# A change to a kernel

A Trainium2 kernel in Tile. Each change is traced through the code before it is run; then its result is given, and at the end why.

## The inputs

From the reference program:

~~~python
D_MODEL = 1024
BATCH = 1
SEQ = 256
DEPTH = 1
DEC_BATCH = 1
DEC_SEQ = 256
PAST_LEN = 128
GRID_W = 64
N_MEM = 256
MLSTM_HEADS = 4
MLSTM_DH = D_MODEL // 8
MLSTM_W = MLSTM_HEADS * MLSTM_DH
MLSTM_CHUNK = 128
ATTN_DH = 128
ATTN_HEADS = D_MODEL // ATTN_DH
KV_HEADS = 2
ATTN_GROUP = ATTN_HEADS // KV_HEADS
ATTN_W = ATTN_HEADS * ATTN_DH
Q_BLOCK = 128
ROPE_AXIS_DIM = ATTN_DH // 2
ROPE_THETA = 10000.0
MEM_HEADS = 4
MEM_DH = 128
MEM_W = MEM_HEADS * MEM_DH
N_BRANCH = 3
D_FF = ((8 * D_MODEL // 3 + 127) // 128) * 128
CONV_W = 3
DEEPNORM_ALPHA = (2.0 * DEPTH) ** 0.25
DEEPNORM_BETA = (8.0 * DEPTH) ** -0.25
LN_EPS = 1e-5
IN_SPLITS = (MLSTM_W, MLSTM_W, MLSTM_W, MLSTM_W, 4 * MLSTM_HEADS,
             ATTN_W, KV_HEADS * ATTN_DH, KV_HEADS * ATTN_DH, MEM_W, N_BRANCH * D_MODEL)
IN_W = sum(IN_SPLITS)
kernel_name = "hybrid_mlstm_gqa_mem_encoder"
~~~

The reference program's inputs, by name, type and shape:

~~~text
x_prompt: float32 [1, 256, 1024]
x_sample: float32 [1, 256, 1024]
mem_prompt: float32 [1, 256, 1024]
mem_sample: float32 [1, 256, 1024]
ln_in_g: float32 [1024]
ln_in_b: float32 [1024]
w_in: float32 [1, 1024, 7184]
mlstm_gate_bias: float32 [1, 16]
mlstm_conv_w: float32 [1, 3, 1024]
mlstm_conv_b: float32 [1, 1024]
mlstm_norm_g: float32 [1, 512]
attn_q_norm_g: float32 [1, 128]
attn_k_norm_g: float32 [1, 128]
w_mem_kv: float32 [1, 1024, 1024]
w_branch_mlstm: float32 [1, 512, 1024]
w_branch_attn: float32 [1, 1024, 1024]
w_branch_mem: float32 [1, 512, 1024]
w_out: float32 [1, 1024, 1024]
ln1_g: float32 [1, 1024]
ln1_b: float32 [1, 1024]
w_ffn_up: float32 [1, 1024, 5632]
ffn_conv_w: float32 [1, 3, 5632]
ffn_conv_b: float32 [1, 5632]
w_ffn_down: float32 [1, 2816, 1024]
ln2_g: float32 [1, 1024]
ln2_b: float32 [1, 1024]
~~~

## The kernel

This version passes the check below. Parts that the changes do not touch are left out, as marked.

~~~python
import math
from collections import deque
from contextlib import ExitStack
import numpy as np
import concourse.bass as bass
import concourse.tile as tile
from concourse import mybir
from concourse.masks import make_identity
from concourse._compat import with_exitstack
F32 = mybir.dt.float32
F32R = mybir.dt.float32r
AF = mybir.ActivationFunctionType
ALU = mybir.AluOpType
AX = mybir.AxisListType
P = 128
D = 1024
KT = D // P
T = 256
NT = 512
NTT = NT // P
HM = 4
# ... lines 22 to 24 left out
DFF = 2816
NF = DFF // P
EPS = 1e-5
ALPHA = 2.0 ** 0.25
SCALE = DH ** -0.5
# ... lines 30 to 43 stand in the diff
        self.pd = pool("pd", 4, space=bass.MemoryType.PSUM)
        self.pa = pool("pa", 4, space=bass.MemoryType.PSUM)
        self.dram = pool("dram", 1, space=bass.MemoryType.DRAM)
        self.jobs = []
        self.side = deque()
    def a(self, name, dtype=F32):
        return self.acts.tile([P, 512], dtype, tag="a", name=name)
    def ps(self, name, dense=False):
        if dense:
            return self.pd.tile([P, 512], F32, tag="pd", name=name)
        return self.pa.tile([P, 512], F32, tag="pa", name=name)
    def sm(self, shape, tag, bufs=2):
        return self.small.tile(shape, F32, tag=tag, name=tag, bufs=bufs)
    def split(self, src, name, scale=None):
        nc = self.nc
        hi, lo = self.a(f"{name}h", F32R), self.a(f"{name}l", F32R)
        n = src.free_size()
        h, l = hi[:, :n], lo[:, :n]
        if scale is None:
            nc.scalar.copy(h, src)
            nc.vector.tensor_tensor(l, src, h.bitcast(F32), op=ALU.subtract)
        else:
            nc.scalar.activation(h, src, AF.Copy, scale=scale)
            nc.vector.scalar_tensor_tensor(
# ... lines 68 to 74 stand in the diff
        nc.sync.dma_start(
            raw[:, :n].rearrange("p (k c) -> p k c", k=nk),
            w[k0 * P : (k0 + nk) * P, c0 : c0 + ncol].rearrange("(k p) c -> p k c", p=P),
# ... lines 78 to 85 stand in the diff
            out, in_, self.mhalf.to_broadcast(list(in_.shape)), op=ALU.pow
        )
    def mm3(self, ps, lh, ll, rh, rl, first, last):
        mm = self.nc.tensor.matmul
        mm(ps, lh, rh, start=first, stop=False)
        mm(ps, lh, rl, start=False, stop=False)
        mm(ps, ll, rh, start=False, stop=last)
    def stat(self, chunk, sub, x, evac, name, k0=0):
        def run():
            wh, wl = chunk()
            ps = self.ps(name, dense=True)
            nk = wh.shape[1]
            c = slice(sub * P, sub * P + P)
            for k in range(nk):
                xh, xl = x[k0 + k]
                self.mm3(ps, wh[:, k, c], wl[:, k, c], xh, xl, k == 0, k == nk - 1)
# ... lines 102 to 129 stand in the diff
                    ts = slice(t * P, t * P + P)
                    for kk in range(2):
                        k = 2 * c + kk
                        xh, xl = x[k]
                        mm = self.nc.tensor.matmul
                        o = box[t][:, :ncol]
                        mm(o, xh[:, ts], wh[:, kk, :], start=(k == 0), stop=False)
                        mm(o, xh[:, ts], wl[:, kk, :], start=False, stop=False)
# ... lines 138 to 146 stand in the diff
    def add_flush(self):
        self.jobs.append((None, self.flush))
    def run_jobs(self):
# ... lines 150 to 165 stand in the diff
        make_identity(nc, self.ident)
        self.anti = cst.tile([P, P], F32, name="anti")
        nc.gpsimd.memset(self.anti, 0.0)
        nc.gpsimd.affine_select(
# ... lines 170 to 177 stand in the diff
        for sgn in (1, -1):
            m = cst.tile([P, P], F32, name=f"mask{sgn}")
            nc.gpsimd.memset(m, 0.0)
            nc.gpsimd.affine_select(
                out=m, in_=m, compare_op=ALU.is_ge, fill=NEG,
                base=0, pattern=[[sgn, P]], channel_multiplier=-sgn,
            )
            self.mask.append(m)
    def late_constants(self):
        nc, io, cst = self.nc, self.io, self.cst
        rows = self.a("rows")[:56, :].rearrange("p (j c) -> p j c", j=4)
        nc.vector.memset(rows, 0.0)
        for j in range(3):
            nc.sync.dma_start(rows[0:44, j, :], io["ffn_conv_w"][0, j].rearrange("(f p) -> f p", p=P))
            nc.sync.dma_start(rows[44:52, j, :], io["mlstm_conv_w"][0, j].rearrange("(f p) -> f p", p=P))
        nc.sync.dma_start(rows[0:44, 3, :], io["ffn_conv_b"][0].rearrange("(f p) -> f p", p=P))
        nc.sync.dma_start(rows[44:52, 3, :], io["mlstm_conv_b"][0].rearrange("(f p) -> f p", p=P))
        nc.sync.dma_start(rows[52:56, 0, :], io["mlstm_norm_g"][0].rearrange("(f p) -> f p", p=P))
        ps = self.ps("colp")
        for j in range(4):
            nc.tensor.transpose(ps[:, j * 56 : j * 56 + 56], rows[:, j, :], self.ident[:56, :56])
        self.col = cst.tile([P, 4, 56], F32, name="col")
# ... lines 200 to 207 left out
        for which, nm in (("q", "attn_q_norm_g"), ("k", "attn_k_norm_g")):
# ... lines 209 to 219 left out
    def gains(self, g, b):
        out = []
        for v in (g, b):
            v = v[0] if len(v.shape) == 2 else v
            t = [self.a("gain") for _ in range(2)]
            for h in range(2):
                self.nc.sync.dma_start(t[h], v[h * 512 : h * 512 + 512].partition_broadcast(P))
            out.append(t)
        return out
    def layer_norm(self, y, gb):
        nc = self.nc
        st = self.sm([P, 2, 6], "lnst")
        for h in range(2):
            nc.vector.bn_stats(st[:, h, :], y[h])
        mv = self.sm([P, 2], "lnmv")
        nc.vector.bn_aggr(mv, st.rearrange("p a b -> p (a b)"))
        r = self.sm([P, 2], "lnr")
        nc.vector.tensor_scalar(r[:, 0:1], mv[:, 1:2], EPS, None, op0=ALU.add)
        self.rsqrt(r[:, 1:2], r[:, 0:1])
        for h in range(2):
            nc.vector.scalar_tensor_tensor(
                y[h], y[h], mv[:, 0:1], gb[0][h], op0=ALU.subtract, op1=ALU.mult
            )
            nc.vector.scalar_tensor_tensor(
                y[h], y[h], r[:, 1:2], gb[1][h], op0=ALU.mult, op1=ALU.add
            )
    def transposed(self, rows, name):
        out = []
        for f in range(KT):
            ps = self.ps(f"{name}p{f}")
            for t in range(NTT):
                nc_in = rows[t][f // 4][:, (f % 4) * P : (f % 4) * P + P]
# ... lines 252 to 270 stand in the diff
        q, prob, probT, o = {}, {}, {}, {}
        def scores(h, g):
            ps = self.ps(f"sc{h}{g}")
            kh, kl = kparts(h)
            qh, ql = q[h]
            ks = slice(g * T, g * T + T)
            for qt in range(2):
                qs = slice(g * T + qt * P, g * T + qt * P + P)
                self.mm3(ps[:, qt * T : qt * T + T], qh[:, qs], ql[:, qs], kh[:, ks], kl[:, ks], True, True)
            s3 = ps.rearrange("p (a b) -> p a b", a=2)
            nm = self.sm([P, 2], "nmax", 4)
            nc.vector.tensor_reduce(nm, s3, axis=AX.X, op=ALU.max, negate=True)
            p = self.a("prob")
            rs = self.sm([P, 2], "rsum", 4)
            for qt in range(2):
                nc.scalar.activation(
                    p[:, qt * T : qt * T + T], s3[:, qt, :], AF.Exp,
                    bias=nm[:, qt : qt + 1], accum_out=rs[:, qt : qt + 1],
# ... lines 289 to 316 left out
        steps = []
        n = len(units)
        for i in range(-1, n + 2):
            def f(i=i):
                if i + 1 < n and units[i + 1][1] == 0:
                    q[units[i + 1][0]] = qparts(units[i + 1][0])
                if i >= 2:
                    values(*units[i - 2])
                if 0 <= i - 1 < n:
                    turn(*units[i - 1])
                if 0 <= i < n:
                    scores(*units[i])
# ... lines 329 to 331 left out
        def f(i, ps):
            nc = self.nc
            w = [self.col[:, j, 44 + i : 45 + i] for j in range(4)]
            y = self.a("mcv")
            self.conv(y, ps, w)
            th = self.a("mth")
            nc.scalar.activation(th, y, AF.Tanh, scale=0.5)
            o = self.a(f"mqk{i}")
            nc.vector.scalar_tensor_tensor(o, th, 1.0, y, op0=ALU.add, op1=ALU.mult)
            out[i] = o
        return f
    def conv(self, y, ps, w):
        nc = self.nc
        nc.scalar.activation(y, ps, AF.Identity, bias=w[3], scale=w[1])
        y3 = y.rearrange("p (g t) -> p g t", g=2)
        p3 = ps.rearrange("p (g t) -> p g t", g=2)
# ... lines 348 to 350 left out
        nc.vector.scalar_tensor_tensor(
            y3[:, :, 0 : T - 1], p3[:, :, 1:T], w[2], y3[:, :, 0 : T - 1], op0=ALU.mult, op1=ALU.add
        )
    def mlstm_inputs(self):
        nc = self.nc
        self.vx = []
        for t in range(NTT):
            v = self.vpool.tile([P, HM, DH + 1], F32, name=f"vx{t}")
            nc.gpsimd.memset(v[:, :, DH : DH + 1], 1.0)
            self.vx.append(v)
        self.oT = {}
        self.gates = {}
    def ev_vog(self, b):
        def f(t, ps):
            nc = self.nc
            vx = self.vx[t]
            if b == 0:
                nc.scalar.copy(vx[:, 0:3, 0:DH], ps[:, 0:384].rearrange("p (h d) -> p h d", h=3))
                return
            if b == 1:
                nc.scalar.copy(vx[:, 3, 0:DH], ps[:, 0:P])
                self.oT[t] = self.a(f"oT{t}")
# ... lines 373 to 380 stand in the diff
                    ps[:, 312 + 8 * d : 320 + 8 * d].rearrange("p (y h) -> p y h", y=2),
                    self.gbias[:, 8 * d : 8 * d + 8].rearrange("p (y h) -> p y h", y=2),
                    op=ALU.add,
                )
            self.gates[t] = g
        return f
    def mlstm_steps(self, qk, hT):
        nc = self.nc
# ... lines 389 to 410 stand in the diff
            nc.vector.scalar_tensor_tensor(lf, fp, 0.0, e, op0=ALU.min, op1=ALU.subtract)
            bl, c, cm = tile8("m_bl"), tile8("m_c"), tile8("m_cm")
            nc.vector.tensor_tensor_scan(bl, keep, lf, 0.0, op0=ALU.mult, op1=ALU.add)
            nc.vector.tensor_tensor(c, li, bl, op=ALU.subtract)
            nc.vector.tensor_tensor_scan(cm, drop, c, 0.0, op0=ALU.add, op1=ALU.max)
            v4 = lambda t: t.rearrange("p (g c i) -> p g c i", g=2, c=2)
            blv, cv, cmv = v4(bl), v4(c), v4(cm)
            cx = self.cst.tile([8, 2], F32, name="m_cx")
            mp = self.cst.tile([8, 2], F32, name="m_mp")
            nc.vector.tensor_scalar(cx, cmv[:, :, 0, P - 1], 0.0, None, op0=ALU.max)
            nc.vector.tensor_tensor(mp, blv[:, :, 0, P - 1], cx, op=ALU.add)
            M = tile8("m_M")
            Mv = v4(M)
            nc.vector.tensor_scalar(Mv[:, :, 0, :], cmv[:, :, 0, :], 0.0, None, op0=ALU.max)
            wt = tile8("m_wt")
            wv = v4(wt)
            for g in range(2):
                nc.vector.tensor_scalar(Mv[:, g, 1, :], cmv[:, g, 1, :], mp[:, g : g + 1], None, op0=ALU.max)
                nc.vector.tensor_scalar(wv[:, g, 0, :], cv[:, g, 0, :], cx[:, g : g + 1], None, op0=ALU.subtract)
                nc.vector.tensor_scalar(
                    wv[:, g, 1, :], Mv[:, g, 1, :], mp[:, g : g + 1], -1.0, op0=ALU.subtract, op1=ALU.mult
                )
            nc.scalar.activation(wt, wt, AF.Exp)
            fl, nM = tile8("m_fl"), e
            nc.vector.tensor_tensor(fl, bl, M, op=ALU.add)
            nc.scalar.activation(fl, fl, AF.Exp, scale=-1.0)
            nc.vector.tensor_scalar(nM, M, -1.0, None, op0=ALU.mult)
            ps = self.ps("colsT")
            for i, q in enumerate((c, wt, fl, nM)):
                for ch in range(4):
                    j = i * 4 + ch
                    nc.tensor.transpose(ps[:, j * 8 : j * 8 + 8], q[:, ch * P : ch * P + P], self.ident[:8, :8])
            cols = self.cst.tile([P, 4, 4, 8], F32, name="m_cols")
            nc.scalar.copy(cols.rearrange("p a b c -> p (a b c)"), ps[:, 0:128])
            ps2 = self.ps("colsB")
            flip = self.cst.tile([P, 16, 4], F32, name="m_flip")
            nc.vector.tensor_copy(flip, cols.rearrange("p a b c -> p (a b) c")[:, :, 4:8])
            nc.tensor.matmul(ps2[:, 0:64], self.anti, flip.rearrange("p a b -> p (a b)"), start=True, stop=True)
# ... lines 449 to 459 stand in the diff
                ps = self.ps(f"kn{t}")
                for h in range(HM):
                    nc.tensor.transpose(ps[:, h * P : h * P + P], qk[4 + h][:, t * P : t * P + P], self.ident)
                kw = self.a("kw")
                w = colq(1, d, t)
                for h in range(HM):
                    nc.vector.tensor_scalar(
                        kw[:, h * P : h * P + P], ps[:, h * P : h * P + P], w[:, h : h + 1], SCALE * 0.25,
                        op0=ALU.mult, op1=ALU.mult,
                    )
                C = self.vpool.tile([P, HM, DH + 1], F32, tag="C", name=f"C{g}{d}", bufs=2)
                for hp in range(2):
# ... lines 472 to 478 left out
                    nc.scalar.copy(
                        C[:, 2 * hp : 2 * hp + 2, :], pc[:, 0:258].rearrange("p (h d) -> p h d", h=2)
                    )
                S["C", g, d] = C
# ... lines 483 to 507 stand in the diff
                ps = self.ps(f"st{t}")
                for h in range(HM):
                    nc.tensor.matmul(
                        ps[:, h * P : h * P + P], qk[4 + h][:, t * P : t * P + P], qk[h][:, t * P : t * P + P],
                        start=True, stop=True,
                    )
                for d in range(2):
                    p = S["p", t, d]
                    nc.vector.scalar_tensor_tensor(p, ps, SCALE * 0.25, p, op0=ALU.mult, op1=ALU.mult)
            return f
        def out(t, h):
            g, c = t // 2, t % 2
            ds = 0 if c == 1 else 1
            def f():
                ps = self.ps(f"num{t}{h}")
                for d in range(2):
                    nc.tensor.matmul(
                        ps[:, d * 129 : d * 129 + 129], S["p", t, d][:, h * P : h * P + P], self.vx[t][:, h, :],
                        start=True, stop=True,
                    )
                nc.tensor.matmul(
                    ps[:, 258:387], qk[h][:, t * P : t * P + P], S["C", g, ds][:, h, :], start=True, stop=True
# ... lines 530 to 542 left out
                hs = S["h", t][:, h * P : h * P + P]
# ... lines 544 to 548 left out
        def norm(t):
            def f():
                hm = S["h", t]
                mv = self.sm([P, HM, 2], "hmv")
                for h in range(HM):
                    st = self.sm([P, 6], "hst", 4)
                    nc.vector.bn_stats(st, hm[:, h * P : h * P + P])
                    nc.vector.bn_aggr(mv[:, h, :], st)
                r = self.sm([P, HM], "hr")
                nc.vector.tensor_scalar(r, mv[:, :, 1], EPS, None, op0=ALU.add)
                self.rsqrt(r, r)
                for h in range(HM):
                    nc.vector.tensor_scalar(
                        hm[:, h * P : h * P + P], hm[:, h * P : h * P + P], mv[:, h, 0:1], r[:, h : h + 1],
                        op0=ALU.subtract, op1=ALU.mult,
                    )
                nc.vector.scalar_tensor_tensor(hm, self.oT[t], 1.0, hm, op0=ALU.add, op1=ALU.mult)
            return f
        def turn(h):
            def f():
                ps = self.ps(f"hmT{h}")
                for t in range(NTT):
                    nc.tensor.transpose(
                        ps[:, t * P : t * P + P], S["h", t][:, h * P : h * P + P], self.ident
# ... lines 573 to 584 stand in the diff
        def f(t, ps):
            nc = self.nc
            x = self.a("rx")
            nc.scalar.copy(x, ps)
            for col, nh, which, sink, (mul, add) in parts:
                n = nh * P
                xs = x[:, col : col + n]
                if which is None:
                    sink(t, xs)
                    continue
                def step(xs=xs, n=n, nh=nh, which=which, sink=sink, mul=mul, add=add):
                    x3 = xs.rearrange("p (h d) -> p h d", h=nh)
                    t1 = self.a("rt1")
                    t2 = self.a("rt2")
                    nc.scalar.activation(t1[:, :n], xs, AF.Square)
                    ss = self.sm([P, 4], "rss", 3)
                    nc.vector.tensor_reduce(
                        ss[:, :nh], t1[:, :n].rearrange("p (h d) -> p h d", h=nh), axis=AX.X, op=ALU.add
                    )
                    nc.vector.tensor_scalar(ss[:, :nh], ss[:, :nh], mul, add, op0=ALU.mult, op1=ALU.add)
                    self.rsqrt(ss[:, :nh], ss[:, :nh])
                    tb = self.rope[which][:, t % 2]
                    nc.vector.tensor_tensor(
                        t1[:, :n].rearrange("p (h d) -> p h d", h=nh), x3,
                        tb[:, 0, :].unsqueeze(1).to_broadcast([P, nh, P]), op=ALU.mult,
                    )
                    for s in range(2):
                        pick = lambda z, s: z.rearrange("p (h x s d) -> p h x s d", h=nh, x=2, s=2)[:, :, :, s, :]
                        tbs = tb[:, 1, :].rearrange("p (x s d) -> p x s d", x=2, s=2)[:, :, s, :]
                        nc.vector.tensor_tensor(
                            pick(t2[:, :n], s), pick(xs, 1 - s),
                            tbs.unsqueeze(1).to_broadcast([P, nh, 2, 32]), op=ALU.mult,
                        )
                    nc.vector.tensor_tensor(t1[:, :n], t1[:, :n], t2[:, :n], op=ALU.add)
                    for h in range(nh):
                        nc.vector.tensor_scalar(
                            t2[:, h * P : h * P + P], t1[:, h * P : h * P + P], ss[:, h : h + 1], None, op0=ALU.mult
                        )
                    sink(t, t2)
                self.side.append(step)
        return f
    def build(self):
# ... lines 627 to 660 stand in the diff
        def cross():
            self.side.extend(
                self.attend(
                    range(HC), lambda h: qcT.pop(h), lambda h: kcT[h],
                    lambda h, g, kt: [z[:, h * P : h * P + P] for z in vc[2 * g + kt]], hcT,
                )
            )
        self.add(cross)
# ... lines 669 to 674 left out
        def turned(key, h, name):
            ps = self.ps(f"rT{key}{h}")
            for t in range(NTT):
                nc.tensor.transpose(ps[:, t * P : t * P + P], qrot[key, t][:, h * P : h * P + P], self.ident)
            return self.split(ps, name)
        def v_sink(t, r):
            if t % 2 == 0:
                va[t // 2] = [self.a(f"va{t // 2}", F32R) for _ in range(2)]
            hi, lo = [z[:, (t % 2) * T : (t % 2) * T + T] for z in va[t // 2]]
# ... lines 684 to 709 left out
        def ev_branch(first, last):
            def f(i, ps):
                s = sig[i]
                if first:
                    merged[i] = self.a(f"mg{i}")
                    nc.vector.scalar_tensor_tensor(merged[i], s, 1.0, ps, op0=ALU.add, op1=ALU.mult)
                    return
                nc.vector.scalar_tensor_tensor(s, s, 1.0, ps, op0=ALU.add, op1=ALU.mult)
                nc.vector.tensor_tensor(merged[i], merged[i], s, op=ALU.add)
                if last:
                    merged[i] = self.split(merged[i], f"mgs{i}")
            return f
        def branch(n, w, hT, nk, first, last, name):
            a, b = [], []
            keep, self.jobs = self.jobs, a
            self.add_stat(w_in, C_G + n * D, KT, xT, ev_gate, f"g{name}")
            self.jobs = b
            self.add_stat(w, 0, KT, [LazyPair(hT, i) for i in range(nk)], ev_branch(first, last), f"b{name}")
            self.jobs = keep
            for p, q in zip(a, b):
                self.jobs += [p, q]
        branch(2, io["w_branch_mem"][0], hcT, HC, True, False, "c")
        qk = {}
        self.add(self.mlstm_inputs)
        self.add_stat(w_in, C_QK, 8, xT, self.ev_conv_silu(qk), "qk")
        for b, (c0, n) in enumerate(((C_V, 384), (C_V + 384, 328), (C_V + 712, 328))):
            self.add_nat(w_in, c0, n, xT, self.ev_vog(b), f"vog{b}")
        self.add_flush()
        self.add(lambda: self.side.extend(self.mlstm_steps(qk, hmT)))
        branch(1, io["w_branch_attn"][0], haT, HA, False, False, "a")
# ... lines 740 to 746 stand in the diff
        def load_y():
            for t in range(NTT):
                y[t] = []
                for h in range(2):
                    r = self.a(f"y{t}{h}")
                    nc.sync.dma_start(r, xd[t, h])
                    y[t].append(r)
            y["gb"] = self.gains(io["ln1_g"], io["ln1_b"])
        def residual(t, h, ps):
            nc.vector.scalar_tensor_tensor(y[t][h], y[t][h], ALPHA, ps, op0=ALU.mult, op1=ALU.add)
# ... lines 757 to 773 stand in the diff
                    mm(ps, xh[:, ts], wl[:, k % 2, :], start=False, stop=False)
# ... lines 775 to 782 stand in the diff
            def ev(i, ps):
                w = [self.col[:, j, which * NF + f : which * NF + f + 1] for j in range(4)]
                u = self.a("up")
                self.conv(u, ps, w)
                if which == 0:
                    nc.scalar.activation(u, u, AF.Gelu_apprx_tanh)
                    up[f] = u
                    return
                hf[f] = self.a(f"hf{f}")
# ... lines 792 to 798 stand in the diff
        acc = {}
        hs = {}
# ... lines 801 to 806 stand in the diff
            mm = nc.tensor.matmul
            mm(o, xh[:, ts], wh[:, 0, cs], start=(f == 0), stop=False)
            mm(o, xh[:, ts], wl[:, 0, cs], start=False, stop=False)
            mm(o, xl[:, ts], wh[:, 0, cs], start=False, stop=(f == NF - 1))
        dn = [self.chunk(w_dn, f, 1, 0, D) for f in range(NF)]
        def down(f):
            def run():
                if f == 0:
# ... lines 815 to 833 stand in the diff
                        down_mm(f, t, half, *parts[f])
                for half in range(2):
                    residual(t, half, acc[t, half])
                self.layer_norm(y[t], gb2)
                dst = io["out"][t // 2]
                for half in range(2):
                    nc.sync.dma_start(
# ... lines 841 to 850 stand in the diff
    def __iter__(self):
        return iter(self.d[self.i])
class LazyItem(LazyPair):
    pass
@with_exitstack
def encoder(ctx: ExitStack, tc: tile.TileContext, io):
    Encoder(ctx, tc, io).build()
_INS = [
    "x_prompt", "x_sample", "mem_prompt", "mem_sample", "ln_in_g", "ln_in_b", "w_in",
# ... lines 860 to 863 left out
def _rope_table():
    t = np.arange(T)
    inv = (10000.0 ** (-np.arange(0, 64, 2, dtype=np.float64) / 64)).astype(np.float32)
    out = np.zeros((T, 2, DH), np.float32)
    for axis, pos in enumerate((t // 64, t % 64)):
# ... lines 869 to 874 left out
def kernel(**inputs):
# ... lines 876 to 880 left out
    io = {
# ... lines 882 to 891 left out
~~~

## The check

Each version is built for the chip and then run in the instruction-level simulator with its race detector on. The run must end, and the outputs must be finite and agree with the reference within bounds. A version can fail by a data race, a semaphore race, a deadlock, NaN or inf, wrong values, a read of memory that it has not written, or a refusal by the build. The simulator fills memory that was never written with NaN and refuses most reads of bytes that still belong to an earlier tile. Tile gives a tile its slot at its first write; tiles of one tag take their slots in the order in which the code first writes them, while other ready work may be reordered; a deadlock over slots is found when the kernel is built.

## Change 1, to the kernel above

~~~diff
--- before.py
+++ after.py
@@ -30,14 +30,16 @@
 NEG = -1.0e30
 C_QK, C_V, C_QA, C_KV, C_QC, C_G = 0, 1024, 2064, 3088, 3600, 4112
 LOOKAHEAD = 3
-NA = 58
+NW = 6
+NA = 62
+EARLY = 2
 class Encoder:
     def __init__(self, ctx, tc, io):
         self.tc, self.nc, self.io = tc, tc.nc, io
         pool = lambda name, bufs, **kw: ctx.enter_context(tc.tile_pool(name=name, bufs=bufs, **kw))
         self.cst = pool("cst", 1)
-        self.wraw = pool("wraw", 4)
-        self.whl = pool("whl", 5)
+        self.wraw = pool("wraw", 3)
+        self.whl = pool("whl", NW)
         self.acts = pool("acts", NA)
         self.vpool = pool("vpool", 1)
         self.small = pool("small", 2)
@@ -68,7 +70,7 @@
                 l, src, scale, h.bitcast(F32), op0=ALU.mult, op1=ALU.subtract
             )
         return hi, lo
-    def prep(self, w, k0, nk, c0, ncol):
+    def prep(self, w, k0, nk, c0, ncol, pieces=1):
         nc = self.nc
         n = nk * ncol
         raw = self.wraw.tile([P, 1024], F32, tag="raw", name="raw")
@@ -78,8 +80,10 @@
         )
         hi = self.whl.tile([P, 1024], F32R, tag="hi", name="whi")
         lo = self.whl.tile([P, 1024], F32R, tag="lo", name="wlo")
-        nc.scalar.copy(hi[:, :n], raw[:, :n])
-        nc.vector.tensor_tensor(lo[:, :n], raw[:, :n], hi[:, :n].bitcast(F32), op=ALU.subtract)
+        for i in range(pieces):
+            s = slice(i * n // pieces, (i + 1) * n // pieces)
+            nc.scalar.copy(hi[:, s], raw[:, s])
+            nc.vector.tensor_tensor(lo[:, s], raw[:, s], hi[:, s].bitcast(F32), op=ALU.subtract)
         return [t[:, :n].rearrange("p (k c) -> p k c", k=nk) for t in (hi, lo)]
     def rsqrt(self, out, in_):
         self.nc.gpsimd.tensor_tensor(
@@ -102,28 +106,21 @@
             evac(ps)
         return run
     def chunk(self, *args):
-        box = []
-        def make():
-            if not box:
-                box.append(self.prep(*args))
-        def get():
-            make()
-            return box[0]
-        return make, get
+        return Chunk(self, args)
     def add_stat(self, w, c0, ntile, x, evac, name):
         nk = len(x)
         per = max(1, 1024 // (nk * P))
         for i in range(ntile):
             if i % per == 0:
-                make, get = self.chunk(w, 0, nk, c0 + i * P, per * P)
-            self.jobs.append((make, self.stat(get, i % per, x, lambda p, i=i: evac(i, p), f"{name}{i}")))
+                ch = self.chunk(w, 0, nk, c0 + i * P, per * P)
+            self.jobs.append(([ch], self.stat(ch.get, i % per, x, lambda p, i=i: evac(i, p), f"{name}{i}")))
     def add_nat(self, w, c0, ncol, x, evac, name):
         nk = len(x)
         box = {}
         for c in range(nk // 2):
-            make, get = self.chunk(w, 2 * c, 2, c0, ncol)
-            def run(c=c, get=get):
-                wh, wl = get()
+            ch = self.chunk(w, 2 * c, 2, c0, ncol)
+            def run(c=c, ch=ch):
+                wh, wl = ch.get()
                 for t in range(NTT):
                     if c == 0:
                         box[t] = self.ps(f"{name}{t}", dense=True)
@@ -138,9 +135,9 @@
                         mm(o, xl[:, ts], wh[:, kk, :], start=False, stop=(k == nk - 1))
                     if c == nk // 2 - 1:
                         evac(t, box[t])
-            self.jobs.append((make, run))
+            self.jobs.append(([ch], run))
     def add(self, fn):
-        self.jobs.append((lambda: None, fn))
+        self.jobs.append(([], fn))
     def flush(self):
         while self.side:
             self.side.popleft()()
@@ -150,16 +147,27 @@
         jobs = self.jobs
         nxt = 0
         flushes = [i for i, j in enumerate(jobs) if j[0] is None] + [len(jobs)]
-        for i, (make, run) in enumerate(jobs):
+        last = {}
+        for i, (chunks, _) in enumerate(jobs):
+            for c in chunks or ():
+                last[id(c)] = i
+        live = lambda i: sum(1 for c in made if last[id(c)] >= i)
+        made = []
+        for i, (chunks, run) in enumerate(jobs):
             while nxt < len(jobs) and nxt <= i + LOOKAHEAD:
-                if jobs[nxt][0] is not None:
-                    jobs[nxt][0]()
+                new = [c for c in jobs[nxt][0] or () if c not in made]
+                if nxt > i and live(i) + len(new) > NW:
+                    break
+                for c in new:
+                    c.get()
+                    made.append(c)
                 nxt += 1
             run()
             left = next(f for f in flushes if f >= i) - i
             for _ in range(-(-len(self.side) // max(1, left))):
                 if self.side:
                     self.side.popleft()()
+        self.jobs = []
     def constants(self):
         nc, io, cst = self.nc, self.io, self.cst
         self.ident = cst.tile([P, P], F32, name="ident")
@@ -170,8 +178,6 @@
             out=self.anti, in_=self.anti, compare_op=ALU.not_equal, fill=1.0,
             base=-(P - 1), pattern=[[1, P]], channel_multiplier=1,
         )
-        self.ones = cst.tile([P, P], F32, name="ones")
-        nc.vector.memset(self.ones, 1.0)
         self.mhalf = cst.tile([P, 1], F32, name="mhalf")
         nc.vector.memset(self.mhalf, -0.5)
         self.mask = []
@@ -252,19 +258,33 @@
                 self.nc.tensor.transpose(ps[:, t * P : t * P + P], nc_in, self.ident)
             out.append(self.split(ps, f"{name}{f}"))
         return out
-    def load_rows(self, a, b, name):
-        rows = []
-        for t in range(NTT):
-            src = (a if t < 2 else b)[0]
-            r = []
-            for h in range(2):
-                x = self.a(f"{name}{t}{h}")
-                self.nc.sync.dma_start(
-                    x, src[(t % 2) * P : (t % 2) * P + P, h * 512 : h * 512 + 512]
-                )
-                r.append(x)
-            rows.append(r)
-        return rows
+    def load_row(self, pair, t, name):
+        r = []
+        for h in range(2):
+            x = self.a(f"{name}{t}{h}")
+            self.nc.sync.dma_start(
+                x, pair[t // 2][0, (t % 2) * P : (t % 2) * P + P, h * 512 : h * 512 + 512]
+            )
+            r.append(x)
+        return r
+    def turn_part(self, rows, ts, out, name):
+        nc = self.nc
+        n = len(ts) * P
+        per = 512 // n
+        cs = slice(ts[0] * P, ts[0] * P + n)
+        for f0 in range(0, KT, per):
+            ps = self.ps(f"{name}p{f0}")
+            for j in range(per):
+                f = f0 + j
+                for i, t in enumerate(ts):
+                    src = rows[t][f // 4][:, (f % 4) * P : (f % 4) * P + P]
+                    nc.tensor.transpose(ps[:, j * n + i * P : j * n + i * P + P], src, self.ident)
+            for j in range(per):
+                if f0 + j not in out:
+                    out[f0 + j] = (self.a(f"{name}{f0 + j}h", F32R), self.a(f"{name}{f0 + j}l", F32R))
+                hi, lo = [z[:, cs] for z in out[f0 + j]]
+                nc.scalar.copy(hi, ps[:, j * n : j * n + n])
+                nc.vector.tensor_tensor(lo, ps[:, j * n : j * n + n], hi.bitcast(F32), op=ALU.subtract)
     def attend(self, heads, qparts, kparts, v, hT):
         nc = self.nc
         units = [(h, g) for h in heads for g in range(2)]
@@ -373,8 +393,10 @@
                 nc.scalar.activation(self.oT[t][:, 0:200], ps[:, P:328], AF.Tanh, scale=0.5)
                 return
             nc.scalar.activation(self.oT[t][:, 200:512], ps[:, 0:312], AF.Tanh, scale=0.5)
-            g = self.cst.tile([P, 2, 2, 8], F32, name=f"gate{t}")
-            nc.gpsimd.memset(g, 0.0)
+            if t == 0:
+                self.gt = self.a("gates")
+                nc.gpsimd.memset(self.gt, 0.0)
+            g = self.gt[:, t * P : t * P + P].rearrange("p (d y h) -> p d y h", d=2, y=2)
             for d in range(2):
                 nc.vector.tensor_tensor(
                     g[:, d, :, 4 * d : 4 * d + 4],
@@ -389,22 +411,22 @@
         steps = []
         S = {}
         def rows():
-            r = []
-            for y in range(2):
-                ps = self.ps(f"rows{y}")
-                for g in range(2):
-                    for c in range(2):
-                        o = ps[0:8, (2 * g + c) * P : (2 * g + c + 1) * P]
-                        nc.tensor.matmul(o, self.gates[2 * g + c][:, 0, y, :], self.ident, start=True, stop=False)
-                        nc.tensor.matmul(o, self.gates[2 * g + 1 - c][:, 1, y, :], self.anti, start=False, stop=True)
-                r.append(ps[0:8, :])
-            li, fp = r
+            ps = self.ps("rows")
+            for g in range(2):
+                for c in range(2):
+                    o = ps[0:64, (2 * g + c) * P : (2 * g + c + 1) * P]
+                    fwd = self.gates[2 * g + c][:, 0].rearrange("p y h -> p (y h)")
+                    bwd = self.gates[2 * g + 1 - c][:, 1].rearrange("p y h -> p (y h)")
+                    nc.tensor.matmul(o, fwd, self.ident, start=True, stop=False)
+                    nc.tensor.matmul(o, bwd, self.anti, start=False, stop=True)
+            li = ps[0:8, :]
             tile8 = lambda n: self.a(n)[0:8, :]
             keep, drop = tile8("m_keep"), tile8("m_drop")
             for z, bulk, head in ((keep, 1.0, 0.0), (drop, 0.0, NEG)):
                 nc.gpsimd.memset(z, bulk)
                 nc.gpsimd.memset(z.rearrange("p (a b) -> p a b", a=4)[:, :, 0:1], head)
-            e, lf = tile8("m_e"), tile8("m_lf")
+            fp, e, lf = tile8("m_fp"), tile8("m_e"), tile8("m_lf")
+            nc.scalar.copy(fp, ps[32:40, :])
             nc.scalar.activation(e, fp, AF.Abs)
             nc.scalar.activation(e, e, AF.Exp, scale=-1.0)
             nc.scalar.activation(e, e, AF.Ln, bias=1.0)
@@ -449,11 +471,29 @@
             bcols = self.cst.tile([P, 4, 4, 4], F32, name="m_bcols")
             nc.scalar.copy(bcols.rearrange("p a b c -> p (a b c)"), ps2[:, 0:64])
             S["cols"], S["bcols"] = cols, bcols
+            nat = self.cst.tile([P, 4, 2, 4], F32, name="m_nat")
+            for t in range(NTT):
+                for d in range(2):
+                    nc.gpsimd.tensor_copy(nat[:, t, d, :], colq(3, d, t))
+            S["nat"] = nat
         def colq(q, d, t):
             if d == 0:
                 return S["cols"][:, q, t, 0:4]
             return S["bcols"][:, q, t ^ 1, :]
-        steps.append(rows)
+        def spread():
+            ps = self.ps("natT")
+            nc.tensor.transpose(ps[0:32, 0:P], S["nat"].rearrange("p a b c -> p (a b c)"), self.ident)
+            r = self.cst.tile([32, P], F32, name="m_natT")
+            nc.scalar.copy(r, ps[0:32, 0:P])
+            md = self.dram.tile([NTT, 2, 512], F32, name="md")
+            nc.sync.dma_start(md.rearrange("a b (h c) -> (a b h) c", h=HM), r)
+            S["md"] = md
+            load(0)
+        def load(t):
+            for d in range(2):
+                p = S["p", t, d] = self.a("pw")
+                nc.sync.dma_start(p, S["md"][t, d].partition_broadcast(P))
+        steps += [rows, spread]
         def state(g, d):
             t = 2 * g + d
             def f():
@@ -483,25 +523,16 @@
             return f
         def weights(t, d):
             def f():
-                dg = self.a("diag")
-                nm = colq(3, d, t)
-                for h in range(HM):
-                    nc.vector.tensor_scalar(
-                        dg[:, h * P : h * P + P], self.ident, nm[:, h : h + 1], None, op0=ALU.mult
-                    )
-                ps = self.ps(f"mb{t}{d}")
-                nc.tensor.matmul(ps, self.ones, dg, start=True, stop=True)
-                p = self.a("pw")
-                nc.vector.tensor_tensor(
-                    p.rearrange("p (h t) -> p h t", h=HM), ps.rearrange("p (h t) -> p h t", h=HM),
-                    self.mask[d].unsqueeze(1).to_broadcast([P, HM, P]), op=ALU.add,
+                p = S["p", t, d]
+                p3 = p.rearrange("p (h t) -> p h t", h=HM)
+                nc.gpsimd.tensor_tensor(
+                    p3, p3, self.mask[d].unsqueeze(1).to_broadcast([P, HM, P]), op=ALU.add
                 )
                 cc = colq(0, d, t)
                 for h in range(HM):
                     nc.scalar.activation(
                         p[:, h * P : h * P + P], p[:, h * P : h * P + P], AF.Exp, bias=cc[:, h : h + 1]
                     )
-                S["p", t, d] = p
             return f
         def qkt(t):
             def f():
@@ -573,12 +604,15 @@
                     )
                 hT[h] = self.split(ps, f"hm{h}", scale=self.ng[:, h : h + 1])
             return f
-        for g in range(2):
-            steps += [state(g, 0), state(g, 1)]
-            for t in (2 * g, 2 * g + 1):
+        steps += [state(g, d) for g in range(2) for d in range(2)]
+        for t in range(NTT + 1):
+            if t < NTT:
                 steps += [weights(t, 0), weights(t, 1), qkt(t)]
-                steps += [out(t, h) for h in range(HM)]
-                steps.append(norm(t))
+                if t + 1 < NTT:
+                    steps.append(lambda t=t: load(t + 1))
+            if t > 0:
+                steps += [out(t - 1, h) for h in range(HM)]
+                steps.append(norm(t - 1))
         steps += [turn(h) for h in range(HM)]
         return steps
     def ev_rope(self, parts, eps_scale):
@@ -627,34 +661,73 @@
         nc, io = self.nc, self.io
         w_in, w_kv = io["w_in"][0], io["w_mem_kv"][0]
         self.constants()
-        mem = self.load_rows(io["mem_prompt"], io["mem_sample"], "mem")
-        first = [self.chunk(w_kv, 0, KT, i * P, P) for i in range(2)]
-        x = self.load_rows(io["x_prompt"], io["x_sample"], "x")
-        gb = self.gains(io["ln_in_g"], io["ln_in_b"])
-        memT = self.transposed(mem, "mT")
+        mems = (io["mem_prompt"], io["mem_sample"])
+        mem, memT, vchunk, vps = {}, {}, [], {}
+        def v_chunk():
+            vchunk.append(self.prep(w_kv, 2 * len(vchunk), 2, 512, 512, 2))
+        def v_part(t, cs):
+            if t not in vps:
+                vps[t] = self.ps(f"vc{t}", dense=True)
+            ts = slice(t * P, t * P + P)
+            for k in [2 * c + kk for c in cs for kk in range(2)]:
+                (xh, xl), (wh, wl) = memT[k], [z[:, k % 2, :] for z in vchunk[k // 2]]
+                mm = nc.tensor.matmul
+                mm(vps[t], xh[:, ts], wh, start=(k == 0), stop=False)
+                mm(vps[t], xh[:, ts], wl, start=False, stop=False)
+                mm(vps[t], xl[:, ts], wh, start=False, stop=(k == KT - 1))
+            if cs[-1] == 3:
+                vc[t] = self.split(vps[t], f"vc{t}")
         kcT, vc = {}, {}
+        mem[0] = self.load_row(mems, 0, "mem")
+        v_chunk()
+        self.turn_part(mem, [0], memT, "mT0")
+        v_chunk()
+        mem[1] = self.load_row(mems, 1, "mem")
+        v_part(0, [0])
+        v_part(0, [1])
+        v_chunk()
+        self.turn_part(mem, [1], memT, "mT1")
+        v_part(1, [0, 1])
+        v_chunk()
+        mem[2] = self.load_row(mems, 2, "mem")
+        v_part(0, [2, 3])
+        v_part(1, [2, 3])
+        mem[3] = self.load_row(mems, 3, "mem")
+        self.turn_part(mem, [2], memT, "mT2")
+        v_part(2, [0, 1, 2, 3])
+        self.turn_part(mem, [3], memT, "mT3")
+        v_part(3, [0, 1, 2, 3])
+        mem.clear()
+        memT = [memT[k] for k in range(KT)]
         def ev_split(out, name, scale=None):
             def f(i, ps):
                 out[i] = self.split(ps, f"{name}{i}", scale)
             return f
-        xT = []
+        xs = (io["x_prompt"], io["x_sample"])
+        x, xT = {}, {}
         xd = self.dram.tile([NTT, 2, P, 512], F32, name="xd")
         def x_norm(t):
-            def f():
-                self.layer_norm(x[t], gb)
-                for h in range(2):
-                    nc.sync.dma_start(xd[t, h], x[t][h])
-            return f
+            self.layer_norm(x[t], gb)
+            for h in range(2):
+                nc.sync.dma_start(xd[t, h], x[t][h])
         self.add_stat(w_kv, 0, HC, memT, ev_split(kcT, "kcT"), "kc")
-        self.add_nat(w_kv, 512, 512, memT, ev_split(vc, "vc"), "vc")
-        self.side.extend(x_norm(t) for t in range(NTT))
+        for i, ((ch,), _) in enumerate(self.jobs[:3]):
+            ch.get()
+            x[i] = self.load_row(xs, i, "x")
+            if i == 0:
+                gb = self.gains(io["ln_in_g"], io["ln_in_b"])
+        x[3] = self.load_row(xs, 3, "x")
+        norms = [(0,), (1, 2), (3,), ()]
+        for i, (_, run) in enumerate(self.jobs):
+            for t in norms[i]:
+                x_norm(t)
+            if i == 3:
+                self.turn_part(x, range(NTT), xT, "xT")
+            run()
+        self.jobs = []
+        x.clear()
+        xT = [xT[k] for k in range(KT)]
         self.side.append(self.late_constants)
-        def x_turn():
-            xT.extend(self.transposed(x, "xT"))
-        self.side.append(x_turn)
-        self.add_flush()
-        self.run_jobs()
-        self.jobs = []
         qcT = {}
         hcT, haT, hmT = {}, {}, {}
         self.add_stat(w_in, C_QC, HC, xT, ev_split(qcT, "qcT", SCALE), "qc")
@@ -740,7 +813,6 @@
         self.add_flush()
         branch(0, io["w_branch_mlstm"][0], hmT, HM, False, True, "m")
         self.run_jobs()
-        self.jobs = []
         w_out = io["w_out"][0]
         mT = [merged[i] for i in range(KT)]
         y = {}
@@ -757,17 +829,14 @@
         self.add(load_y)
         self.add_nat(w_out, 0, 512, mT, lambda t, ps: residual(t, 0, ps), "o0")
         half = [self.chunk(w_out, 2 * c, 2, 512, 512) for c in range(4)]
-        for c in range(4):
-            self.jobs.append((half[c][0], (lambda: None) if c < 3 else None))
         w_up = io["w_ffn_up"][0]
-        x2T = []
-        def second_half():
-            parts = [g() for _, g in half]
-            for t in range(NTT):
+        x2T = {}
+        def second_half(t):
+            def f():
                 ps = self.ps(f"o1{t}", dense=True)
                 ts = slice(t * P, t * P + P)
                 for k in range(KT):
-                    wh, wl = parts[k // 2]
+                    wh, wl = half[k // 2].get()
                     xh, xl = mT[k]
                     mm = nc.tensor.matmul
                     mm(ps, xh[:, ts], wh[:, k % 2, :], start=(k == 0), stop=False)
@@ -775,8 +844,11 @@
                     mm(ps, xl[:, ts], wh[:, k % 2, :], start=False, stop=(k == KT - 1))
                 residual(t, 1, ps)
                 self.layer_norm(y[t], y["gb"])
-            x2T.extend(self.transposed([y[t] for t in range(NTT)], "x2T"))
-        self.jobs[-1] = (half[3][0], second_half)
+                if t == 2:
+                    self.turn_part(y, [0, 1], x2T, "x2T")
+            return f
+        for c in range(4):
+            self.jobs.append((half, second_half(c)))
         hf = {}
         up = {}
         def ev_up(f, which):
@@ -792,7 +864,28 @@
                 nc.vector.tensor_tensor(hf[f], up[f], u, op=ALU.mult)
             return ev
         xs = [LazyItem(x2T, k) for k in range(KT)]
-        for f in range(NF):
+        early = [(f, which) for f in range(EARLY) for which in range(2)]
+        eps = {}
+        for g in range(2):
+            for f, which in early:
+                if g == 0:
+                    eps[f, which, "w"] = self.chunk(w_up, 0, KT, which * DFF + f * P, P)
+                ch = eps[f, which, "w"]
+                def run(g=g, f=f, which=which, ch=ch):
+                    if g == 0:
+                        eps[f, which] = self.ps(f"ue{f}{which}", dense=True)
+                    elif (f, which) == early[0]:
+                        self.turn_part(y, [2, 3], x2T, "x2T")
+                    ps = eps[f, which]
+                    wh, wl = ch.get()
+                    gs = slice(g * T, g * T + T)
+                    for k in range(KT):
+                        xh, xl = x2T[k]
+                        self.mm3(ps[:, gs], wh[:, k], wl[:, k], xh[:, gs], xl[:, gs], k == 0, k == KT - 1)
+                    if g == 1:
+                        ev_up(f, which)(0, ps)
+                self.jobs.append(([ch], run))
+        for f in range(EARLY, NF):
             self.add_stat(w_up, f * P, 1, xs, ev_up(f, 0), f"ua{f}")
             self.add_stat(w_up, DFF + f * P, 1, xs, ev_up(f, 1), f"ub{f}")
         w_dn = io["w_ffn_down"][0]
@@ -801,6 +894,8 @@
         z = {}
         TAIL = 4
         def down_mm(f, t, half, wh, wl):
+            if f not in hs:
+                hs[f] = self.split(hf[f], f"hs{f}")
             xh, xl = hs[f]
             ts, cs = slice(t * P, t * P + P), slice(half * 512, half * 512 + 512)
             o = acc[t, half]
@@ -815,19 +910,14 @@
                     for t in range(NTT):
                         for half in range(2):
                             acc[t, half] = self.ps(f"dn{t}{half}", dense=(t >= 2))
-                wh, wl = dn[f][1]()
+                wh, wl = dn[f].get()
                 for t in range(NTT):
                     for half in range(2):
                         down_mm(f, t, half, wh, wl)
             return run
-        def down_prep(f):
-            def make():
-                dn[f][0]()
-                hs[f] = self.split(hf[f], f"hs{f}")
-            return make
         def tail():
             gb2 = self.gains(io["ln2_g"], io["ln2_b"])
-            parts = {f: dn[f][1]() for f in range(NF - TAIL, NF)}
+            parts = {f: dn[f].get() for f in range(NF - TAIL, NF)}
             for t in range(NTT):
                 for half in range(2):
                     for f in range(NF - TAIL, NF):
@@ -841,10 +931,16 @@
                         dst[0, (t % 2) * P : (t % 2) * P + P, half * 512 : half * 512 + 512], y[t][half]
                     )
         for f in range(NF - TAIL):
-            self.jobs.append((down_prep(f), down(f)))
-        for f in range(NF - TAIL, NF):
-            self.jobs.append((down_prep(f), tail if f == NF - 1 else (lambda: None)))
+            self.jobs.append(([dn[f]], down(f)))
+        self.jobs.append((dn[NF - TAIL :], tail))
         self.run_jobs()
+class Chunk:
+    def __init__(self, enc, args):
+        self.enc, self.args, self.parts = enc, args, None
+    def get(self):
+        if self.parts is None:
+            self.parts = self.enc.prep(*self.args)
+        return self.parts
 class LazyPair:
     def __init__(self, d, i):
         self.d, self.i = d, i
~~~

### Trace

1. The diff, hunk by hunk.
 - Constants and pools: `NW = 6`, `NA` 58 to 62, `wraw` 4 to 3, `whl` 5 to 6.
 - `prep`: splits its hi/lo writes into `pieces`.
 - `chunk`, `add_stat`, `add_nat`, `run_jobs`: `Chunk` objects, and a cap of `NW` live chunks.
 - `constants`: `ones` is removed.
 - `load_row`, `turn_part`: replace `load_rows`, and transpose by row subset into `pa` banks.
 - `ev_vog`: one `gates` tile of tag `a` replaces four `cst` tiles.
 - `rows`: one PSUM tile of 64 rows; new `m_fp`, `m_nat`.
 - `spread`, `load`: -M goes through DRAM tile `md` and returns by broadcast.
 - `weights`: the mask add moves to GpSimd; the matmul with `ones` goes.
 - Step list: all four `state` steps first, `out` one chunk behind.
 - `build`: memory V projection by row, x rows by job, `second_half` per row, early up-projection, lazy `hs`, tail chunks.

2. `run_jobs`, `whl` slots. Around w_out, job 0 is `load_y`, jobs 1 to 4 are o0, jobs 5 to 8 share `half`. At i=2, live is 3 and 4 are new, so 7 > 6 breaks. At i=3, live is 2 and 2+4=6, so all four are prepared. At i=6 the first early chunk gives 5, at i=7 the second gives 6, and at i=8 a third would be 7, so it breaks. At i=9 `half` is dead and early chunks 3 and 4 fit. A forced prep (`nxt == i`) comes only at i=0, when no other chunk is live. The live count never exceeds the 6 slots.

3. Opening. `v_chunk` evaluates `2 * len(vchunk)` as 0, 2, 4, 6. `v_part(0, [0])` reads k=0,1 from `vchunk[0]`, columns 0:128 of `memT`, written by `turn_part(mem, [0], ...)`. `v_part(1, [0, 1])` follows the transposition of row 1. Each `vps[t]` owns one `pd` bank, with `start` only at k=0, and four banks are used. The kc chunks make seven `whl` tiles, but the V chunks' last reader `v_part(3, ...)` stands earlier. These close.

4. `rows`, shapes. `self.gt[:, t*P:t*P+P]` as (d y h) with d=y=2 has h=32, so `[:, 0]` merged is 64 columns and the output is `ps[0:64]`. Row y=1 begins at partition 32, matching `ps[32:40]`. The memset at t=0 covers the padding. `fp` is copied to SBUF partitions 0:8 before its readers. Closed.

5. `spread` and `load`. `nat` row order (t, d, h) transposes to 32 rows; `md` viewed `(a b h) c` has uniform stride 128, so `md[t, d]` holds -M by head and token. The broadcast gives the same values as the matmul of ones with the diagonal. `S["p", t, d]` is set by `load(t)` before `weights(t, ...)`: t=0 in `spread`, t+1 after `qkt(t)`. The GpSimd add touches SBUF only, as the Trainium skill's PSUM page requires. Tile tracks the write of `md` before the reads.

6. Early up-projection. `eps` holds four `pd` banks from g=0 to g=1, and no other dense tile is first written between. For g=1 the `start` clears the bank's bits, not its data (the Trainium skill's PSUM page), and the g=0 group is complete, so columns 0:256 survive. `x2T` columns 256:512 are written at the first g=1 job, after `second_half(3)`. Closed.

7. Space. `wraw` 12288, `whl` 49152, `acts` 126976: 188416 bytes. `vpool`: four `vx` and two `C` of 2064, each padded to 2080, make 12480, giving 200896. Visible `cst` tiles include ident 512, anti 512, masks 1024, col 896, `m_cols` 512, `m_flip` 256, `m_bcols` 256, `m_nat` 128, `m_natT` 512, with rope tables probably 4096, about 8.7 to 9 KB. With `small` 2592 bytes the sum is near 212.4 KB against about 212,800 bytes. Some constants are in left-out lines, so an overflow cannot be shown.

8. The step list. Before, order was state(0,0), state(0,1), outs of t=0,1, then state(1,0), state(1,1). Now `steps += [state(g, d) for g in range(2) for d in range(2)]` puts four states ahead of any `out`. Each allocates `C = self.vpool.tile(..., tag="C", ..., bufs=2)`, a line the diff does not touch. Does a third C find a slot?

9. By hand. C00 and C01 take both slots. `out(t, h)` reads `S["C", g, ds]`, with ds=1 for c=0 and 0 for c=1: t=0 reads C01, t=1 reads C00. So no C slot frees until the outs of t=0 or t=1 have run. The copy `nc.scalar.copy(C[:, 2*hp ...], pc[...])` of C10 must wait for the readers of C00 or of C01, which stand later in the code.

10. Can the scheduler move the outs ahead? Other ready work may be reordered, so the ACT copy alone does not prove a cycle. What `out(0, h)` needs is `qkt(0)`'s `ps = self.ps(f"st{t}")` and then `self.ps(f"num{t}{h}")`, both of tag `pa` with 4 banks, first written in code order. Before them come kn2, two pc tiles of state(1,0), kn3, two pc tiles of state(1,1). Kn tiles free after `kw`. Each pc is released only by its copy into C. Pc of state(1,0) holds two banks, and pc of state(1,1) two more: 4 of 4. `st0` then has no bank; without it no out runs, C00 and C01 stay held, and the pc copies never go. The circle is C slot, pc bank, st0, out, C slot.

11. The allocation of `pc` is in left-out lines 472 to 478. The neighbouring side-step tiles all call `self.ps(name)` without `dense`, which fits tag `pa`. Were it `pd`, four pc tiles would occupy that tag while the outs used `pa`, and the outs could perhaps advance. The over-subscription of tag C itself, four tiles in program order with two slots and readers after all four, rests on printed lines.

12. Remaining places. Lazy `hs[f]` is split at its first use in `down_mm`, after `hf[f]`. The tail takes four chunks, within 6. `late_constants` runs after the first job of the next `run_jobs`, before `self.col` and `rope` are used. These hold.

13. Weighing. The values trace correctly, and space is close but not shown to overflow. The fault met first is the C tag: four states against two slots, with pc banks blocking the PSUM tag that the releasing readers need. The forecast is a slot deadlock, found while the kernel is built, with the unseen pc tag as the main doubt.

Verdict before the run: it deadlocks (chance of passing: 14 in 100).

### Result

The version deadlocked.

~~~text
DeadlockException: Deadlock detected!
Tile C10_3656 (needed by I-3660, InstTensorCopy from kernel.py::519) is waiting for a slot of tag 'C' of pool 'vpool' (bufs=2); all of that tag's slots are held by C00_3585, C01_3637.
Tile st0_3727 (needed by I-3728, InstMatmult from kernel.py::541) is waiting for a slot of tag 'pa' of pool 'pa' (bufs=4); all of that tag's slots are held by C100_3657, C101_3661, C110_3676, C111_3680.
Tile ga4_4127 (needed by I-4128, InstMatmult from kernel.py::94) is waiting for a slot of tag 'pd' of pool 'pd' (bufs=4); all of that tag's slots are held by ba2_3925, ba3_4049, ga2_3847, ga3_3989.
Tile whi_4321 (needed by I-4323, InstTensorCopy from kernel.py::85) is waiting for a slot of tag 'hi' of pool 'whl' (bufs=6); all of that tag's slots are held by whi_3921, whi_3985, whi_4045, whi_4123, whi_4187, whi_4258.
Tile raw_4566 (needed by I-4567, InstDMACopy from kernel.py::77) is waiting for a slot of tag 'raw' (without tag= or offset=, a tile's tag is its name) of pool 'wraw' (bufs=3); all of that tag's slots are held by raw_4319, raw_4389, raw_4515.
If the tiles on a line above must be live at the same time, raise bufs= for their tag or give some of them another tag.
  line 984, in kernel: with tile.TileContext(nc) as tc:
~~~

## Trying a fix

Steps 8 to 10 found this circle. C10_3656 waits while C00_3585 and C01_3637 hold tag C; st0_3727 waits behind C100, C101, C110 and C111, which confirms the pa tag. A repair must place the g=1 states after out(1, h), without growing tight SBUF.

~~~diff
--- before.py
+++ after.py
@@ -605,5 +605,5 @@
                 hT[h] = self.split(ps, f"hm{h}", scale=self.ng[:, h : h + 1])
             return f
-        steps += [state(g, d) for g in range(2) for d in range(2)]
+        steps += [state(0, d) for d in range(2)]
         for t in range(NTT + 1):
             if t < NTT:
@@ -614,4 +614,6 @@
                 steps += [out(t - 1, h) for h in range(HM)]
                 steps.append(norm(t - 1))
+            if t == 2:
+                steps += [state(1, d) for d in range(2)]
         steps += [turn(h) for h in range(HM)]
         return steps
~~~

The readers of C01 and C00, out(0, h) and out(1, h), now precede the writes of C10 and C11, and out(2, h) still follows both. Two C slots suffice, and no pool grows. The kw tiles now coexist with four pw tiles, but norm(1) comes first, so the a count should stay below its earlier peak. The SBUF total of step 7 and later slots the deadlock hid remain the risks. Chance of passing: 74 in 100.

The patched version passed the check.

The run confirms that two C slots suffice with the new order, and that no later slot wait or space overflow fails the check; the patched version was not run on a chip. The patch cures the fault, giving up the g=1 states' head start. "must place the g=1 states after out(1, h)" is too strict: `state(1, 0)` needs one slot, which `out(0, h)` frees, so it could follow at t == 1, untested.

## Why change 1 failed

The deciding rule, that a tag's slots are given in first-write order, comes from the statement of the check. Before the change each g ran its two `state` steps and then its own outs, so C10 and C11 were written after the readers of C00 and C01 and `bufs=2` was enough. The patched version restores that order and cures the fault for the check.

On a chip. The build stops while the instructions are being ordered, so no program exists and nothing reaches a chip.

The trace in hindsight. Steps 8 to 10 decided it, and they hold. Step 11's doubt, the pc tag in left-out lines, is settled by the message. Step 7 rested on left-out constants; the patched version, which only moves steps, shows that the space fits. Step 3 counts seven chunks at the opening, four for V and three taken ahead for kc; it misses an eighth, the fourth kc chunk, made in its own job, and that one too waits only for readers that stand earlier.

To carry over. When a change reorders steps so that producers of a tag run ahead of the readers that release it, count the tiles of that tag alive before the first release against its `bufs`. Then check whether the stalled producers hold slots of any other tag that those readers need, as the PSUM banks of tag `pa` were here.
